# A change to a kernel

A Trainium2 kernel in raw Bass. Each change is traced through the code before it is run; then its result is given, and at the end why.

## The inputs

From the reference program:

~~~python
D_MODEL = 1024
BATCH = 1
SEQ = 512
DEPTH = 1
HEAD_DIM = 64
ATTN_HEADS = 8
ATTN_W = ATTN_HEADS * HEAD_DIM
CONV_W = 256
MEM_HEADS = 4
MEM_W = MEM_HEADS * HEAD_DIM
MIX_W = ATTN_W + CONV_W + MEM_W
N_MEM = 256
DILATED_PATTERNS = ((128, 1), (512, 4), (2048, 16))
ROPE_THETA = 500000.0
ROT_DIM = HEAD_DIM // 4
CONV_K = 31
FFN_CONV_K = 3
D_FF = 2816
IN_COLS = 3 * ATTN_W + 2 * CONV_W + MEM_W
SPLITS = (ATTN_W, 2 * ATTN_W, 3 * ATTN_W, 3 * ATTN_W + 2 * CONV_W)
NORM_EPS = 1e-6
NEG_INF = -1e30
DEPTH_2 = 2
FOX_HEADS = 8
NSA_HEADS = 8
NSA_KV_HEADS = 2
NSA_GROUP = NSA_HEADS // NSA_KV_HEADS
CMP_BLOCK = 32
CMP_STRIDE = 16
CMP_HIDDEN = 4 * HEAD_DIM
SEL_BLOCK = 64
SEL_TOPK = 16
WINDOW = 512
Q_BLOCK = 128
ROPE_DIM = HEAD_DIM // 4
D_FF_2 = 4 * D_MODEL
RMS_EPS = 1e-6
FORGET_BIAS_INIT = 3.0
FORCE_SCORE = 1e6
NEG_BIG = -1e30
FOX_W = FOX_HEADS * HEAD_DIM
NSA_W = NSA_HEADS * HEAD_DIM
KV_W = NSA_KV_HEADS * HEAD_DIM
D_IN = sum(SPLITS_2)
def setup_inputs(seed=0):
    out = dict(first_inputs(seed))
    for name, value in second_inputs(seed + 1).items():
        if name != "x":
            out[name + "_2"] = value
    return out
def setup_inputs(seed=0):
    import zlib
    import numpy as np
    out = dict(_drawn_inputs(seed))
    spreads = {}
    factors = {'mix_norm_g': 6.98,
     'mem_norm_g': 8.0,
     'q_norm_g': 8.0,
     'k_norm_g': 8.0,
     'mq_norm_g': 8.0,
     'mk_norm_g': 8.0,
     'conv_dw_b': 4.167,
     'conv_ln_g': 6.126,
     'conv_ln_b': 7.287,
     'ffn_norm_g': 3.717,
     'ffn_dw_b': 3.722,
     'norm_mix_2': 7.44,
     'b_forget_2': 5.378,
     'cmp_pos_2': 8.0,
     'cmp_b1_2': 8.0,
     'cmp_b2_2': 8.0,
     'norm_mlp_2': 3.831,
     'norm_final_2': 2.867}
    for name, (base, spread) in spreads.items():
        noise = np.random.default_rng([zlib.crc32(name.encode()), seed]).standard_normal(out[name].shape)
        drawn = base * np.exp(spread * noise) if base else spread * noise
        out[name] = __import__('jax').numpy.asarray(drawn.astype(out[name].dtype))
    for name, factor in factors.items():
        out[name] = (out[name] * factor).astype(out[name].dtype)
    return out
~~~

## The kernel

This version passes the check below. Parts that the changes do not touch are left out, as marked.

~~~python
import numpy as np
import concourse.bass as bass
from concourse import mybir
from contextlib import ExitStack
P = 128
S = 512
D = 1024
DC = D // P
HD = 64
NMEM = 256
CONV_K, CONV_W = 31, 256
HALO = CONV_K // 2
FF1, FF2 = 2816, 4096
LAYERS = 2
CMP_LEN, CMP_STEP = 32, 16
NCMP = (S - CMP_LEN) // CMP_STEP + 1
EPS = 1e-6
BIG = 1e30
TT = S // P
RING = 3
B_IN1, B_OUT1, B_UP1, B_DOWN1 = 0, 22, 30, 74
DOWN1_BLOCKS = 3
B_L = B_DOWN1 + DC * DOWN1_BLOCKS
IN1_ORDER = [("ga", 0), ("gg", 0), ("ga", 1), ("gg", 1), ("q", 0), ("v", 0), ("q", 1), ("v", 1), ("q", 2), ("v", 2),
             ("q", 3), ("v", 3), ("k", 0), ("km", 0), ("k", 1), ("km", 1), ("k", 2), ("vm", 0), ("k", 3), ("qm", 0),
             ("qm", 1), ("vm", 1)]
IN1_TAPS = [0] * 4 + [1] * 11 + [2] * 9
IN2, TURNS, GATES, BOTH, OUT2, UPDOWN = 0, 7, 31, 47, 55, 63
LAYER_BLOCKS = UPDOWN + 64
NBLOCKS = B_L + LAYERS * LAYER_BLOCKS
_PAR = [("mix_g", 8), ("mem_g", 8), ("ffn_g", 8), ("q_g", 1), ("k_g", 1), ("mq_g", 1), ("mk_g", 1),
        ("conv_w", 2 * CONV_K), ("conv_b", 2), ("ln_g", 2), ("ln_b", 2), ("ffn_w", 44 * 3),
        ("ffn_b", 44), ("inv_freq", 1), ("eps", 1), ("eps64", 1), ("norm_final", 8)]
for _l in range(LAYERS):
    _PAR += [(f"norm_mix{_l}", 8), (f"norm_mlp{_l}", 8), (f"fgate_b{_l}", 1), (f"pos_k{_l}", 16),
             (f"pos_v{_l}", 16), (f"b1_k{_l}", 2), (f"b1_v{_l}", 2), (f"b2_k{_l}", 1), (f"b2_v{_l}", P),
             (f"w2_k{_l}", 2 * P), (f"w2_v{_l}", P)]
PAR, _at = {}, 0
for _n, _w in _PAR:
    PAR[_n] = (_at, _w)
    _at += _w
NPAR = _at
def build(nc, xT, memT, positions, wstream, params, fconst, bconst, lncount, trig2, out):
    dt = mybir.dt
    f32, f32r, bf16 = dt.float32, dt.float32r, dt.bfloat16
    ALU, ACT, AX = mybir.AluOpType, mybir.ActivationFunctionType, mybir.AxisListType
    ctx = ExitStack()
    with ctx:
        KIB = 1024
        base = 16512
        def at(name, shape, dtype, offset):
            return nc.alloc_sbuf_tensor_at(name, [P, *shape], dtype, offset=base + offset)
        def sem(name):
            return ctx.enter_context(nc.semaphore(name))
# ... lines 55 to 60 left out
        R = 84 * KIB
        T = R + 88 * KIB
# ... lines 63 to 66 left out
        km = at("km", [2, 2, NMEM], f32, R + 36 * KIB)
# ... lines 68 to 93 left out
        qb = at("qb", [4, S], f32, R + 32 * KIB)
        ksw = at("ksw", [2, 2, S], f32, R + 40 * KIB)
        vsw = at("vsw", [2, TT, P], f32, R + 48 * KIB)
        kc = at("kc", [2, NCMP], f32, R + 52 * KIB)
# ... lines 98 to 120 left out
        sq = at("sq", [2, S], f32, T)
        rt = at("rt", [S], f32, T + 4 * KIB)
        ri = at("ri", [S], f32, T + 6 * KIB)
        tmp = at("tmp", [3, S], f32, T + 8 * KIB)
# ... lines 125 to 134 left out
        Q = T + 16 * KIB
# ... lines 136 to 143 left out
        cols = at("cols", [4, 64], f32, Q + 32)
        cmpc = at("cmpc", [4, TT, 8], f32, Q + 32 + 1024)
        assert base + Q + 64 + 1024 + 512 <= nc.sbuf_usable_end
        ident, rot, headmean, mean1024, mean256 = (fc[:, i * P:(i + 1) * P] for i in range(5))
# ... lines 148 to 152 left out
        def pcol(name, i=0, n=1):
            a = PAR[name][0] + i
            return par[:, a:a + n]
        ps = [ctx.enter_context(nc.psum_tensor(f"bank{i}", [P, S], f32)) for i in range(8)]
        w_loaded = [sem(f"w_loaded{i}") for i in range(RING)]
        zero_set, w_rounded, w_split, blocks_done = sem("zero_set"), sem("w_rounded"), sem("w_split"), sem("blocks_done")
        x_loaded = [sem(f"x_loaded{n}") for n in range(4)]
        mem_loaded, par_loaded, mask_loaded, pos_loaded, lnc_loaded = (
            sem(n) for n in ("mem_loaded", "par_loaded", "mask_loaded", "pos_loaded", "lnc_loaded"))
        norm_sq, norm_sum, norm_rt, norm_full, norm_hi, norm_lo = (
            sem(n) for n in ("norm_sq", "norm_sum", "norm_rt", "norm_full", "norm_hi", "norm_lo"))
        norm_acc, norm_ri, norm_row = sem("norm_acc"), sem("norm_ri"), sem("norm_row")
        act_took, dve_took, dve_chain, act_chain = (
            sem(n) for n in ("act_took", "dve_took", "dve_chain", "act_chain"))
        qk_sq, qk_sum, qk_rt = sem("qk_sq"), sem("qk_sum"), sem("qk_rt")
        rotated, roped, v_turned, v_kept = sem("rotated"), sem("roped"), sem("v_turned"), sem("v_kept")
        trig_angle, trig_ready = sem("trig_angle"), sem("trig_ready")
        scored, row_min, row_exp, p_turned, p_kept, pv_done, o_kept = (
            sem(n) for n in ("scored", "row_min", "row_exp", "p_turned", "p_kept", "pv_done", "o_kept"))
        conv_taps, ln_sum, ln_centred, ln_sq, ln_rt, ln_full, ln_hi, ln_lo = (
            sem(n) for n in ("conv_taps", "ln_sum", "ln_centred", "ln_sq", "ln_rt", "ln_full", "ln_hi", "ln_lo"))
        o_turned, o_hi, o_lo = sem("o_turned"), sem("o_hi"), sem("o_lo")
        ff_lin, ff_silu, ff_full, ff_hi, ff_lo = (
            sem(n) for n in ("ff_lin", "ff_silu", "ff_full", "ff_hi", "ff_lo"))
        mix_full, mix_rounded, mix_split = sem("mix_full"), sem("mix_rounded"), sem("mix_split")
        fg_turned, fg_abs, fg_exp, fg_log, fg_cum, fg_parts = (
            sem(n) for n in ("fg_turned", "fg_abs", "fg_exp", "fg_log", "fg_cum", "fg_parts"))
# ... lines 180 to 184 left out
        tiles, taken = [], {"act": 0, "dve": 0}
        TAKER = {"q": "dve", "k": "dve", "qm": "dve", "km": "dve", "v": "act", "vm": "act", "ga": "dve",
                 "gg": "act", "add": "dve", "fg": "dve", "fu": "dve", "cp": "act", "kz": "act",
                 "gate": "act", "qr": "act", "kr": "act", "cmp": "act", "w1": "act", "sig": "act",
                 "fox": "dve", "nsa": "dve", "relu": "act"}
        def tile(kind, i, block, n, bank=None):
            who = TAKER[kind]
            taken[who] += 1
            tiles.append((kind, i, block, n, len(tiles) % 4 if bank is None else bank, who, taken[who]))
            return len(tiles) - 1
        IN1 = []
# ... lines 196 to 204 left out
        LIN = []
# ... lines 206 to 222 left out
        def filled(t):
            return tiles[t][2] + tiles[t][3]
        def took(t):
            return (act_took if tiles[t][5] == "act" else dve_took), tiles[t][6]
        NORM_AFTER = {2: OUT1, 3: DN1, 4: LIN[0]["out"], 5: LIN[0]["down1"], 6: LIN[1]["out"], 7: LIN[1]["down1"]}
        NORM_G = {0: "mix_g", 1: "mem_g", 2: "ffn_g", 3: "norm_mix0", 4: "norm_mlp0", 5: "norm_mix1",
                  6: "norm_mlp1", 7: "norm_final"}
        U1 = [("b1", h, t) for h in range(8) for t in range(TT)] + [("mem", h, t) for h in range(4) for t in range(TT)]
        UF = [("fox", h, t) for h in range(8) for t in range(TT)]
        UN = [(k, h, t) for k in ("sel", "win") for h in range(8) for t in range(TT)]
# ... lines 233 to 238 left out
        NU = len(units)
        def width(u):
            kind, _, t = units[u][:3]
            return S if kind == "b1" else NMEM if kind == "mem" else P * (t + 1)
        def turn_bank(u1, c):
            return (u1 + c) % 3 if c < 3 else c
        LN_AT, TURN_AT = 33, (38, 40, 42, 44)
        LIN_OF = {FIRST["fox", l]: l for l in range(LAYERS)}
        RUNS = [(RING, B_L + TURNS), (B_L + TURNS + 24, B_L + LAYER_BLOCKS + TURNS),
# ... lines 248 to 250 left out
        def _(sp):
# ... lines 252 to 255 left out
            sp.dma_start(mem_x[:, :, :], memT).then_inc(mem_loaded, 16)
            def load(slot, b, unsplit_before=False):
                if unsplit_before:
                    sp.wait_ge(blocks_done, b + (1 - RING))
                else:
                    sp.wait_ge(w_split, b + (1 - RING))
                sp.dma_start(w_raw[:, slot, :], wstream[b]).then_inc(w_loaded[slot], 16)
            for b0, b1 in RUNS:
                with sp.Fori(0, (b1 - b0) // RING) as turn:
# ... lines 265 to 273 left out
        def _(pool):
            def split(slot, loads, b, first=False):
                pool.wait_ge(w_loaded[slot], loads * 16)
                if not first:
                    pool.wait_ge(blocks_done, b + (1 - RING))
                nc.gpsimd.tensor_tensor(w_hi[:, slot, :], w_raw[:, slot, :], zeros,
                                        ALU.add).then_inc(w_rounded, 1)
                pool.wait_ge(w_rounded, b + 1)
                nc.gpsimd.tensor_tensor(w_lo[:, slot, :], w_raw[:, slot, :], w_hi[:, slot, :].bitcast(f32),
                                        ALU.subtract).then_inc(w_split, 1)
# ... lines 284 to 306 left out
        def _(pe):
# ... lines 308 to 328 left out
            def linear_w1(t):
                kind, n, block_, _, bank, _, _ = tiles[t]
                pe.wait_ge(*took(last_on_bank[bank]))
                last_on_bank[bank] = t
                for c in range(16):
                    b_, j = block_ + c // 8, c % 8
                    if j == 0:
                        pe.wait_ge(w_split, b_ + 1)
                    mm = nc.tensor.matmul(ps[bank][:, 0:2 * NCMP], w_raw[:, b_ % RING, j * P:(j + 1) * P],
                                          cmp_g[:, n // 2, c * 2 * NCMP:(c + 1) * 2 * NCMP], start=c == 0, stop=c == 15)
                    if j == 7:
                        mm.then_inc(blocks_done, 1)
# ... lines 341 to 354 left out
            def norm_spread(n, cols_=S):
                pe.wait_ge(norm_ri, n + 1)
                for t in range(cols_ // P):
                    col = ri[:, t:t + 1]
                    mm = nc.tensor.matmul(ps[7][:, t * P:(t + 1) * P], bass.AP(col.tensor, col.offset, [col.ap[0], [0, P]]),
                                          ident, start=True, stop=True)
                mm.then_inc(norm_row, 1)
            def norm(n):
                norm_mean(n)
                norm_spread(n)
            def linear_pair(ta, tb, ready):
                for c in range(DC):
                    linear(ta, hn_hi, hn_lo, S, DC, ready, part=(c, c + 1))
                    linear(tb, hn_hi, hn_lo, S, DC, part=(c, c + 1))
            def turn_tile(src, bank, n, rows=P):
                for t in range(n):
                    mm = nc.tensor.transpose(ps[bank][:, t * rows:(t + 1) * rows], src[0:rows, t * P:(t + 1) * P],
                                             ident[0:rows, 0:rows])
                return mm
            def rotate(n, src, cols_=S):
                if n:
                    pe.wait_ge(roped, n)
                nc.tensor.matmul(ps[5][:, 0:cols_], rot, src, start=True, stop=True).then_inc(rotated, 1)
            def turn_out(src, bank):
                for t in range(TT):
                    mm = nc.tensor.transpose(ps[bank][:, t * P:(t + 1) * P], src[:, t, :], ident)
                mm.then_inc(o_turned, 1)
            def attend(u0, u1, gates_from=None, gate_tiles=()):
                for i in range(u0, u1 + 4):
# ... lines 384 to 438 left out
                    if gates_from is not None and i >= u1:
                        c = i - u1
                        if c == 3:
                            pe.wait_ge(*took(gate_tiles[-1]))
                        turn_out(oa[:, :, c * P:(c + 1) * P], turn_bank(u1, c))
            def between1(i):
# ... lines 445 to 463 left out
                        mm = nc.tensor.transpose(ps[3][:, t * P:(t + 1) * P], o1[:, t, c * P:(c + 1) * P], ident)
                    mm.then_inc(o_turned, 1)
            def compressed(u0, n):
                t, step = n // 8, n % 8
                done = TT * LIN_OF[u0] + t
                if step == 1:
                    if t == 0:
                        pe.wait_ge(cmp_kept, 2 * (LIN_OF[u0] + 1))
                        pe.wait_ge(*took(last_on_bank[3]))
                    else:
                        pe.wait_ge(c_o, done)
                    nc.tensor.matmul(ps[3][:, 0:8 * NCMP], identb, cmask[:, t, :], start=True, stop=False)
                    for slot in range(8):
                        mm = nc.tensor.matmul(ps[3][:, slot * NCMP:(slot + 1) * NCMP], qb[:, slot % 4, t * P:(t + 1) * P],
                                              kc[:, slot // 4, :], start=False, stop=slot == 7)
                    mm.then_inc(c_scored, 1)
                if step == 4:
                    pe.wait_ge(c_prob, done + 1)
                    for g in range(2):
                        mm = nc.tensor.transpose(ps[3][:, g * P:(g + 1) * P],
                                                 cprob[:, 4 * g:4 * g + 4, :].rearrange("p a b -> p (a b)"), ident)
                    mm.then_inc(c_turned, 1)
                if step == 6:
                    pe.wait_ge(c_kept, done + 1)
                    for g in range(2):
                        mm = nc.tensor.matmul(ps[3][:, g * 256:(g + 1) * 256], cprobT[:, g * P:(g + 1) * P],
                                              vbd[:, g, :], start=True, stop=True)
                    mm.then_inc(c_pv, 1)
            def turn_outputs(n0, sources):
                for n, src in enumerate(sources):
                    k = n0 + n
                    if n >= 2:
                        pe.wait_ge(o_lo, k - 1)
                    for t in range(TT):
                        mm = nc.tensor.transpose(ps[4 + n % 2][:, t * P:(t + 1) * P], src[:, t, :], ident)
                    mm.then_inc(o_turned, 1)
            pe.wait_ge(par_loaded, 32)
            norm(0)
            qk, rope_n, v_n = {}, {}, {}
            for t in IN1:
                k = tiles[t][0]
                if k in ("q", "k", "qm", "km"):
                    qk[t] = len(qk)
                if k in ("q", "k"):
                    rope_n[t] = len(rope_n)
                if k in ("v", "vm"):
                    v_n[t] = len(v_n)
            for i in range(len(IN1) + 2):
                if i < len(IN1):
                    t = IN1[i]
                    if tiles[t][0] in ("km", "vm"):
                        linear(t, mn_hi, mn_lo, NMEM, DC, (norm_lo, DC) if tiles[t][:2] == ("km", 0) else None)
                    elif i == 0:
                        linear_pair(t, IN1[1], (norm_lo, 0))
                        norm_mean(1, NMEM)
                    elif i == 2:
                        linear(t, hn_hi, hn_lo, S, DC, part=(0, 2))
                        norm_spread(1, NMEM)
                        linear(t, hn_hi, hn_lo, S, DC, part=(2, DC))
                    elif i > 2:
                        linear(t, hn_hi, hn_lo, S, DC)
                if 0 <= i - 1 < len(IN1):
                    t = IN1[i - 1]
                    kind, w = tiles[t][0], NMEM if tiles[t][0] in ("km", "vm") else S
                    if t in qk:
                        pe.wait_ge(qk_sq, qk[t] + 1)
                        if qk[t]:
                            pe.wait_ge(qk_rt, qk[t])
                        nc.tensor.matmul(ps[4][:, 0:w], headmean, sq[:, qk[t] % 2, 0:w], start=True,
                                         stop=True).then_inc(qk_sum, 1)
                    if t in v_n:
                        pe.wait_ge(*took(t))
                        if v_n[t]:
                            pe.wait_ge(v_kept, v_n[t])
                        turn_tile(vt1[:, v_n[t] % 2, :], 6, w // P).then_inc(v_turned, 1)
                if 0 <= i - 2 < len(IN1) and IN1[i - 2] in rope_n:
                    t = IN1[i - 2]
                    pe.wait_ge(*took(t))
                    rotate(rope_n[t], tmp[:, rope_n[t] % 2, :])
            pe.wait_ge(dve_took, tiles[IN1_LAST["dve"]][6])
            pe.wait_ge(act_took, tiles[IN1_LAST["act"]][6])
            pe.wait_ge(v_kept, len(v_n))
            pe.wait_ge(roped, len(rope_n))
            attend(0, len(U1))
            pe.wait_ge(p_kept, len(U1))
            pe.wait_ge(o_kept, len(U1))
            turn_outputs(4, [o1[:, :, c * P:(c + 1) * P] for c in (4, 5)])
            pe.wait_ge(o_lo, 4)
            linear(OUT1[0], mix_hi, mix_lo, S, DC, part=(0, 4))
            pe.wait_ge(ln_lo, 2)
# ... lines 554 to 564 left out
            for l in range(LAYERS):
# ... lines 566 to 569 left out
                for i in range(len(jobs) + 2):
# ... lines 571 to 580 left out
                    if 0 <= i - 1 < len(jobs):
                        t = jobs[i - 1]
                        kind = tiles[t][0]
                        if kind in ("qr", "kr"):
                            pe.wait_ge(*took(t))
                            rotate(roped_n, tmp[:, roped_n % 2, :])
                            roped_n += 1
                        if kind == "v":
                            pe.wait_ge(*took(t))
                            pe.wait_ge(v_kept, v_done)
                            turn_tile(sq[:, v_done % 2, :], 6, TT).then_inc(v_turned, 1)
                            v_done += 1
                        if kind == "gate":
                            pe.wait_ge(*took(t))
                            turn_tile(fgs[:, :], 4, TT, 32).then_inc(fg_turned, 1)
                    if 0 <= i - 2 < len(jobs) and tiles[jobs[i - 2]][0] == "gate":
                        pe.wait_ge(fg_log, l + 1)
# ... lines 598 to 600 left out
                        mm.then_inc(fg_cum, 1)
                pe.wait_ge(*took(ph["cmp"][1]))
                pe.wait_ge(fg_parts, l + 1)
                for g in range(2):
# ... lines 605 to 607 left out
                mm.then_inc(cmp_out, 1)
                pe.wait_ge(*took(ph["cmp"][3]))
                pe.wait_ge(v_kept, v_done)
                for g in range(2):
# ... lines 612 to 617 left out
                nc.tensor.matmul(ps[5][:, 0:2 * NCMP], rot, t1[:, 0:2 * NCMP], start=True,
                                 stop=True).then_inc(cmp_rot, 1)
                for n in (0, 1, 2):
                    pe.wait_ge(*took(last_on_bank[n]))
                pe.wait_ge(cmp_kept, 2 * (l + 1))
                pe.wait_ge(v_kept, v_done)
# ... lines 624 to 650 left out
        def _(act):
            A = nc.scalar.activation
# ... lines 653 to 655 left out
            def norm(n, src, hi, cols_=S):
                for c in range(DC):
# ... lines 658 to 663 left out
                    elif n:
                        act.wait_ge(norm_sum, n)
                    A(sq[:, c % 2, 0:cols_], src[:, c, :], ACT.Square).then_inc(norm_sq, 1)
                act.wait_ge(norm_sum, n + 1)
                if n == 0:
                    act.wait_ge(par_loaded, 32)
                A(rt[:, 0:cols_ // P], ps[7][:, 0:cols_ // P], ACT.Sqrt, bias=pcol("eps")).then_inc(norm_rt, 1)
                if hi is None:
                    return
                for c in range(DC):
                    act.wait_ge(norm_full, DC * n + c + 1)
                    A(hi[:, c, :], tmp[:, c % 3, 0:cols_], ACT.Copy).then_inc(norm_hi, 1)
            def attend(u0, u1, gates_from=None, gate_tiles=()):
                for i in range(u0, u1 + 2):
# ... lines 678 to 682 left out
                    if g is not None and g >= 0 and (i - gates_from) % 4 == 0:
                        t = gate_tiles[g]
                        act.wait_ge(blocks_done, filled(t))
                        if g == 0:
                            act.wait_ge(pv_done, gates_from)
                        A(sg[:, g, :], ps[3][:, :], ACT.Exp, scale=-1.0).then_inc(act_took, 1)
                    j = i - 2
                    if j >= u0:
                        w = width(j)
                        act.wait_ge(p_turned, j + 1)
                        A(pT[:, j % 3, 0:w], ps[4 + j % 2][:, 0:w], ACT.Copy).then_inc(p_kept, 1)
                    if i < u1:
                        kind, w = units[i][0], width(i)
                        act.wait_ge(row_min, i + 1)
                        src = srow[:, i % 2, :] if kind == "b1" else ps[i % 3][:, 0:w]
                        A(prow[:, i % 3, 0:w], src, ACT.Exp, scale=-1.0, bias=cols[:, 0, i % 64:i % 64 + 1],
                          accum_out=cols[:, 1, i % 64:i % 64 + 1]).then_inc(row_exp, 1)
            def between1(i):
                if i == LN_AT + 2:
                    for c in range(2):
                        act.wait_ge(ln_centred, c + 1)
                        A(sqc[:, c, :], conv_acc[:, c, :], ACT.Square).then_inc(ln_sq, 1)
                if i == LN_AT + 4:
                    act.wait_ge(ln_sum, 2)
                    A(lnr[:, :], ps[3][:, :], ACT.Sqrt, bias=pcol("eps")).then_inc(ln_rt, 1)
                if i - 1 in TURN_AT:
                    c = TURN_AT.index(i - 1)
                    act.wait_ge(o_turned, c + 1)
                    A(mix_hi[:, c, :], ps[3][:, :], ACT.Copy).then_inc(o_hi, 1)
            def compressed(u0, n):
                t, step = n // 8, n % 8
                done = TT * LIN_OF[u0] + t
                if step == 3:
# ... lines 716 to 718 left out
                    A(cprob[:, :, 0:NCMP], crow[:, 0:8 * NCMP].rearrange("p (h n) -> p h n", h=8), ACT.Exp,
                      scale=-1.0).then_inc(c_exp, 1)
                if step == 5:
                    act.wait_ge(c_turned, done + 1)
                    if t:
                        act.wait_ge(c_pv, done)
                    A(cprobT[:, :], ps[3][:, 0:256], ACT.Copy).then_inc(c_kept, 1)
            def keep_turned(n0, dests, banks):
                for n, d in enumerate(dests):
                    act.wait_ge(o_turned, n0 + n + 1)
                    A(d, ps[banks[n]][:, :], ACT.Copy).then_inc(o_hi, 1)
            norm(0, x, hn_hi)
            act.dma_start(lnc[:, :, :], lncount).then_inc(lnc_loaded, 16)
            act.dma_start(bc[:, :], bconst).then_inc(mask_loaded, 16)
            act.wait_ge(mem_loaded, 16)
            norm(1, mem_x, mn_hi, NMEM)
            act.wait_ge(trig_angle, 1)
            A(sin1[:, :], angle[:, 0, :], ACT.Sin).then_inc(trig_ready, 1)
            A(cos1[:, :], angle[:, 1, :], ACT.Sin).then_inc(trig_ready, 1)
            e_of, v_of, e, v = {}, {}, 0, 0
            for t in IN1:
                if tiles[t][0] in ("q", "k", "qm", "km"):
                    e_of[t] = e; e += 1
                if tiles[t][0] in ("v", "vm"):
                    v_of[t] = v; v += 1
            last_normed = None
            for i in range(len(IN1) + 1):
                if i < len(IN1):
                    t = IN1[i]
                    kind, _, _, _, bank = tiles[t][:5]
                    w = NMEM if kind in ("km", "vm") else S
                    act.wait_ge(blocks_done, filled(t))
                    if t in e_of:
                        if e_of[t] >= 2:
                            act.wait_ge(qk_sum, e_of[t] - 1)
                        A(sq[:, e_of[t] % 2, 0:w], ps[bank][:, 0:w], ACT.Square).then_inc(qk_sq, 1)
                    elif t in v_of:
                        if v_of[t] >= 2:
                            act.wait_ge(v_turned, v_of[t] - 1)
                        A(vt1[:, v_of[t] % 2, 0:w], ps[bank][:, 0:w], ACT.Copy).then_inc(act_took, 1)
                    elif kind == "gg":
                        if tiles[t][1]:
                            act.wait_ge(*took(IN1[i - 3]))
                        A(tmp[:, 2, :], ps[bank][:, :], ACT.Sigmoid).then_inc(act_took, 1)
                if i >= 1:
                    t = IN1[i - 1]
                    kind, idx = tiles[t][:2]
                    w = NMEM if kind in ("km", "vm") else S
                    if t in e_of:
                        act.wait_ge(qk_sum, e_of[t] + 1)
                        if last_normed is not None:
                            act.wait_ge(*took(last_normed))
                        last_normed = t
                        q_like = kind in ("q", "qm")
                        A(rt[:, 0:w], ps[4][:, 0:w], ACT.Sqrt, scale=64.0 if q_like else 1.0,
                          bias=pcol("eps64" if q_like else "eps")).then_inc(qk_rt, 1)
                    if t in v_of:
                        act.wait_ge(v_turned, v_of[t] + 1)
                        d = (v1[:, :, idx * P:(idx + 1) * P] if kind == "v" else vm[:, :, idx * P:(idx + 1) * P])
                        A(d, ps[6][:, 0:w].rearrange("p (t n) -> p t n", n=P), ACT.Copy).then_inc(v_kept, 1)
            attend(0, len(U1))
            for c in range(2):
                act.wait_ge(ln_full, c + 1)
                A(lny[:, c, :], lny[:, c, :], ACT.Silu, bias=pcol("ln_b", c)).then_inc(act_chain, 1)
                act.wait_ge(act_chain, c + 1)
                A(mix_hi[:, 4 + c, :], lny[:, c, :], ACT.Copy).then_inc(ln_hi, 1)
            keep_turned(4, [mix_hi[:, c, :] for c in (6, 7)], (4, 5))
            norm(2, x, hn_hi)
            for j in range(22):
                for k in range(2):
# ... lines 789 to 793 left out
                    A(yrow[:, (2 * j + k) % 4, :], ps[tiles[t][4]][:, :], ACT.Identity, scale=pcol("ffn_w", 3 * ch + 1),
                      bias=pcol("ffn_b", ch)).then_inc(ff_lin, 1)
                act.wait_ge(*took(UP1[2 * j]))
                A(yrow[:, (2 * j) % 4, :], yrow[:, (2 * j) % 4, :], ACT.Silu).then_inc(ff_silu, 1)
                act.wait_ge(ff_full, j + 1)
                A(hid1_hi[:, j, :], tmp[:, j % 3, :], ACT.Copy).then_inc(ff_hi, 1)
            roped_n, v_done, turned = 8, 6, 6
            for l in range(LAYERS):
# ... lines 802 to 806 left out
                for i in range(len(jobs) + 1):
                    if i < len(jobs):
# ... lines 809 to 815 left out
                        elif kind == "cp":
                            A(qa[:, idx, :], src[:, :], ACT.Copy, scale=-0.125).then_inc(act_took, 1)
                        elif kind == "kz":
                            A(ka[0:64, idx, 0, :], src[0:64, :], ACT.Copy)
                            A(ka[64:128, idx, 1, :], src[64:128, :], ACT.Copy).then_inc(act_took, 1)
                        elif kind == "v":
                            vi = v_done + idx
                            act.wait_ge(v_turned, vi - 1)
                            A(sq[:, vi % 2, :], src[:, :], ACT.Copy).then_inc(act_took, 1)
                        elif kind == "gate":
                            A(fgs[0:32, :], src[0:32, :], ACT.Identity, bias=par[0:32, PAR[f"fgate_b{l}"][0]:PAR[f"fgate_b{l}"][0] + 1]).then_inc(act_took, 1)
                        elif kind in ("qr", "kr"):
                            rn = roped_n + idx + (4 if kind == "kr" else 0)
                            act.wait_ge(roped, rn - 1)
                            A(tmp[:, rn % 2, :], src[:, :], ACT.Copy,
                              scale=-0.125 if kind == "qr" else 1.0).then_inc(act_took, 1)
                        elif kind == "cmp":
                            if idx:
# ... lines 834 to 838 left out
                    if i >= 1:
                        t = jobs[i - 1]
                        kind, idx = tiles[t][:2]
                        if kind == "v":
                            vi = v_done + idx
                            act.wait_ge(v_turned, vi + 1)
                            d = va[:, :, idx * P:(idx + 1) * P] if idx < 4 else vsw[:, idx - 4, :, :]
                            A(d, ps[6][:, :].rearrange("p (t n) -> p t n", n=P), ACT.Copy).then_inc(v_kept, 1)
                        if kind == "gate":
                            act.wait_ge(fg_abs, l + 1)
                            A(z32[:, 2, :, :], z32[:, 1, :, :], ACT.Exp, scale=-1.0).then_inc(fg_exp, 1)
                roped_n += 6
                v_done += 6
# ... lines 852 to 856 left out
                for m in range(DC):
                    act.wait_ge(mix_full, DC * l + m + 1)
                    A(mx_hi[:, m, :], tmp[:, m % 3, :], ACT.Copy).then_inc(mix_rounded, 1)
                norm(4 + 2 * l, x, hn_hi)
                for half in range(2):
                    for i, t in enumerate(ph[f"up{half}"]):
# ... lines 863 to 867 left out
                        A(tmp[:, n % 3, :], ps[tiles[t][4]][:, :], ACT.Relu).then_inc(act_took, 1)
                        act.wait_ge(*took(t))
                        A(hid_hi[:, i, :], tmp[:, n % 3, :], ACT.Square).then_inc(ff_hi, 1)
            norm(7, x, None)
# ... lines 872 to 876 left out
        def _(dve):
            V = nc.vector
            chain = [0]
            def link(ins):
                chain[0] += 1
                ins.then_inc(dve_chain, 1)
                dve.wait_ge(dve_chain, chain[0])
            def norm_add(n, c, cols_=S):
                dve.wait_ge(norm_sq, DC * n + c + 1)
                if c > 1:
                    dve.wait_ge(norm_acc, (DC - 2) * n + c - 1)
                V.tensor_tensor(acc[:, 0:cols_], sq[:, 0, 0:cols_] if c == 1 else acc[:, 0:cols_],
                                sq[:, c % 2, 0:cols_], ALU.add).then_inc(norm_acc, 1)
            def norm(n, src, hi, lo, cols_=S):
                dve.wait_ge(norm_rt, n + 1)
                V.reciprocal(ri[:, 0:cols_ // P], rt[:, 0:cols_ // P]).then_inc(norm_ri, 1)
                dve.wait_ge(norm_row, n + 1)
                for c in range(DC + 1):
                    if c < DC:
# ... lines 896 to 898 left out
                        V.scalar_tensor_tensor(out=d, in0=src[:, c, :], scalar=pcol(NORM_G[n], c), in1=ps[7][:, 0:cols_],
                                               op0=ALU.mult, op1=ALU.mult).then_inc(norm_full if hi is not None else out_full, 1)
                    if c and hi is not None:
                        dve.wait_ge(norm_full, DC * n + c)
                        dve.wait_ge(norm_hi, DC * n + c)
                        V.tensor_tensor(lo[:, c - 1, :], tmp[:, (c - 1) % 3, 0:cols_], hi[:, c - 1, :].bitcast(f32),
                                        ALU.subtract).then_inc(norm_lo, 1)
            taps = [0]
            def conv_tap():
                n = taps[0]
                if n == 2 * CONV_K:
                    return
                taps[0] += 1
                c, k = n % 2, n // 2
                src, w = conv_in[:, c, k:k + S], pcol("conv_w", c * CONV_K + k)
                if k == 0:
                    ins = V.tensor_scalar(conv_acc[:, c, :], src, w, pcol("conv_b", c), ALU.mult, ALU.add)
                else:
                    dve.wait_ge(conv_taps, n - 1)
                    ins = V.scalar_tensor_tensor(out=conv_acc[:, c, :], in0=src, scalar=w, in1=conv_acc[:, c, :],
                                                 op0=ALU.mult, op1=ALU.add)
                ins.then_inc(conv_taps, 1)
            def between1(i):
                if i < LN_AT:
                    conv_tap()
                if i == LN_AT + 1:
                    dve.wait_ge(ln_sum, 1)
                    for c in range(2):
                        V.tensor_tensor(conv_acc[:, c, :], conv_acc[:, c, :], ps[3][:, :], ALU.subtract).then_inc(ln_centred, 1)
# ... lines 928 to 964 left out
            def attend(u0, u1, gates_from=None, gate_tiles=()):
                for i in range(u0, u1 + 4):
                    g = None if gates_from is None else (i - gates_from - 1) // 4 - 1
                    if g is not None and 0 <= g < len(gate_tiles) - 1:
                        quarter = (i - gates_from - 1) % 4
                        if quarter == 0:
                            dve.wait_ge(*took(gate_tiles[g]))
                            link(V.tensor_scalar(sg[:, g, :], sg[:, g, :], 1.0, None, ALU.add))
                        part = slice(quarter * P, (quarter + 1) * P)
# ... lines 974 to 1011 left out
            def keep_turned(n0, pairs, banks):
                for n, (hi, lo) in enumerate(pairs):
                    dve.wait_ge(o_hi, n0 + n + 1)
                    V.tensor_tensor(lo, ps[banks[n]][:, :], hi.bitcast(f32), ALU.subtract).then_inc(o_lo, 1)
            def add_residual(ts_, n=None):
                for m, t in enumerate(ts_):
                    dve.wait_ge(blocks_done, filled(t))
                    V.tensor_tensor(x[:, m, :], ps[tiles[t][4]][:, :], x[:, m, :], ALU.add).then_inc(dve_took, 1)
                    if n is not None and m >= 2:
                        norm_add(n, m - 1)
# ... lines 1022 to 1027 left out
            TWO_PI = 2 * np.pi
# ... lines 1029 to 1031 left out
            MAGIC = 12582912.0
            PI = 3.1415925
# ... lines 1034 to 1048 left out
            for c in range(1, DC - 1):
                norm_add(1, c, NMEM)
            norm(1, mem_x, mn_hi, mn_lo, NMEM)
            V.memset(km[64:128, :, 0, :], 0.0)
            V.memset(km[0:64, :, 1, :], 0.0)
            V.memset(conv_in[:, :, 0:HALO], 0.0)
            V.memset(conv_in[:, :, HALO + S:], 0.0)
            normed, roped_n = [], 0
            for t in IN1:
                if tiles[t][0] in ("q", "k", "qm", "km"):
                    normed.append(t)
            rope_list = [t for t in normed if tiles[t][0] in ("q", "k")]
            for i in range(len(IN1) + 2):
                if i == 3:
                    dve.wait_ge(trig_ready, 2)
                    V.memset(k1[64:128, :, 0, :], 0.0)
                    link(V.memset(k1[0:64, :, 1, :], 0.0))
                if i < len(IN1) and tiles[IN1[i]][0] == "gg":
                    dve.wait_ge(*took(IN1[i]))
                    c = tiles[IN1[i]][1]
                    V.tensor_tensor(conv_in[:, c, HALO:HALO + S], ps[tiles[IN1[i - 1]][4]][:, :], tmp[:, 2, :],
                                    ALU.mult).then_inc(dve_took, 1)
                if 0 <= i - 1 < len(IN1) and IN1[i - 1] in normed:
                    t = IN1[i - 1]
                    kind, idx, _, _, bank = tiles[t][:5]
                    w = NMEM if kind == "km" else S
                    e = normed.index(t)
                    dve.wait_ge(qk_rt, e + 1)
                    link(V.reciprocal(ri[:, 0:w], rt[:, 0:w]))
                    src = ps[bank]
                    def scaled(d, rows, g):
                        return V.scalar_tensor_tensor(out=d, in0=src[rows, 0:w], scalar=g, in1=ri[rows, 0:w],
                                                      op0=ALU.mult, op1=ALU.mult)
                    everyone = slice(0, P)
                    if kind == "q":
                        scaled(tmp[:, rope_list.index(t) % 2, :], everyone, neg_g[:, 0:1]).then_inc(dve_took, 1)
                    elif kind == "k":
                        scaled(tmp[:, rope_list.index(t) % 2, :], everyone, pcol("k_g")).then_inc(dve_took, 1)
                    elif kind == "qm":
                        scaled(qm[:, idx, :], everyone, neg_g[:, 1:2]).then_inc(dve_took, 1)
                    else:
                        g_ = PAR["mk_g"][0]
                        scaled(km[0:64, idx, 0, :], slice(0, 64), par[0:64, g_:g_ + 1])
                        scaled(km[64:128, idx, 1, :], slice(64, 128), par[64:128, g_:g_ + 1]).then_inc(dve_took, 1)
                for _ in range(IN1_TAPS[i]):
                    conv_tap()
                if 0 <= i - 2 < len(IN1) and IN1[i - 2] in rope_list:
                    t = IN1[i - 2]
                    kind, idx = tiles[t][:2]
                    n = rope_list.index(t)
                    a_ = tmp[:, n % 2, :]
                    dve.wait_ge(*took(t))
                    if n:
                        dve.wait_ge(roped, n)
                    link(V.tensor_tensor(t1[:, :], a_, cos1[:, :], ALU.mult))
                    dve.wait_ge(rotated, n + 1)
                    link(V.tensor_tensor(a_, ps[5][:, :], sin1[:, :], ALU.mult))
                    if kind == "q":
                        V.tensor_tensor(q1[:, idx, :], t1[:, :], a_, ALU.add).then_inc(roped, 1)
                    else:
# ... lines 1109 to 1119 left out
            for j in range(22):
                for k in range(2):
# ... lines 1122 to 1126 left out
                    V.scalar_tensor_tensor(out=y[:, 0:S - 1], in0=src[:, 1:S], scalar=pcol("ffn_w", 3 * ch + 2),
                                           in1=y[:, 0:S - 1], op0=ALU.mult, op1=ALU.add).then_inc(dve_took, 1)
                dve.wait_ge(*took(UP1[2 * j + 1]))
                dve.wait_ge(ff_silu, j + 1)
                V.tensor_tensor(tmp[:, j % 3, :], yrow[:, (2 * j) % 4, :], yrow[:, (2 * j + 1) % 4, :],
# ... lines 1132 to 1138 left out
            for l in range(LAYERS):
# ... lines 1140 to 1151 left out
                for i in range(len(jobs) + 2):
                    if i < len(jobs) and tiles[jobs[i]][0] == "cmp":
                        kv = tiles[jobs[i]][1]
                        dve.wait_ge(*took(jobs[i]))
                        for g in range(2):
                            src = cmp_t[:, g, 0:1]
# ... lines 1158 to 1266 left out
def _blocks(w, chunks=8):
    k, m = w.shape
    kc_, mt_ = k // P, m // P
    w = w.reshape(kc_, P, mt_, P).transpose(2, 1, 0, 3)
    pad = -kc_ % 8
    if pad:
        w = np.concatenate([w, np.zeros((mt_, P, pad, P), w.dtype)], axis=2)
    return w.reshape(mt_, P, (kc_ + pad) // 8, 1024).transpose(0, 2, 1, 3).reshape(-1, P, 1024)
# ... lines 1275 to 1309 left out
    def put(name, a):
        at, w = PAR[name]
        par[:a.shape[0], at:at + w] = a
    def chunks(v):
        return v.reshape(-1, P).T
# ... lines 1315 to 1346 left out
def _inv_freq():
    f = np.float32
    return np.power(f(500000.0), -np.arange(0, 16, 2, dtype=f) / f(16)).astype(f)
# ... lines 1350 to 1357 left out
    headmean = (p[:, None] // HD == p[None, :] // HD).astype(f) / HD
    tri = (np.arange(S)[None, :] >= p[:, None]).astype(f)
    end = np.arange(NCMP) * CMP_STEP + CMP_LEN - 1
# ... lines 1361 to 1384 left out
def kernel(**inputs):
# ... lines 1386 to 1397 left out
    aps = [nc.dram_tensor(n, a.shape, mybir.dt.from_np(a.dtype), kind="ExternalInput").ap() for n, a in arrays.items()]
    out = nc.dram_tensor("out", (P, DC, S), mybir.dt.float32, kind="ExternalOutput").ap()
    build(nc, *aps, out)
    got = run_bass_kernel_spmd(nc, [arrays], core_ids=[0]).results[0]["out"]
    return np.ascontiguousarray(got.transpose(1, 0, 2).reshape(D, S).T)[None]
~~~

## The check

Each version is built for the chip and then run in the instruction-level simulator with its race detector on. The run must end, and the outputs must be finite and agree with the reference within bounds. A version can fail by a data race, a semaphore race, a deadlock, NaN or inf, wrong values, a read of memory that it has not written, or a refusal by the build. The simulator fills memory that was never written with NaN and refuses most reads of bytes that still belong to an earlier tile.

## Change 1, to the kernel above

~~~diff
--- before.py
+++ after.py
@@ -24,7 +24,7 @@
 IN1_ORDER = [("ga", 0), ("gg", 0), ("ga", 1), ("gg", 1), ("q", 0), ("v", 0), ("q", 1), ("v", 1), ("q", 2), ("v", 2),
              ("q", 3), ("v", 3), ("k", 0), ("km", 0), ("k", 1), ("km", 1), ("k", 2), ("vm", 0), ("k", 3), ("qm", 0),
              ("qm", 1), ("vm", 1)]
-IN1_TAPS = [0] * 4 + [1] * 11 + [2] * 9
+IN1_TAPS = [0] * 4 + [2] * 20 + [0]
 IN2, TURNS, GATES, BOTH, OUT2, UPDOWN = 0, 7, 31, 47, 55, 63
 LAYER_BLOCKS = UPDOWN + 64
 NBLOCKS = B_L + LAYERS * LAYER_BLOCKS
@@ -164,7 +164,8 @@
         norm_acc, norm_ri, norm_row = sem("norm_acc"), sem("norm_ri"), sem("norm_row")
         act_took, dve_took, dve_chain, act_chain = (
             sem(n) for n in ("act_took", "dve_took", "dve_chain", "act_chain"))
-        qk_sq, qk_sum, qk_rt = sem("qk_sq"), sem("qk_sum"), sem("qk_rt")
+        qk_sq, qk_sum, qk_rt, qk_ri, qk_row = (
+            sem(n) for n in ("qk_sq", "qk_sum", "qk_rt", "qk_ri", "qk_row"))
         rotated, roped, v_turned, v_kept = sem("rotated"), sem("roped"), sem("v_turned"), sem("v_kept")
         trig_angle, trig_ready = sem("trig_angle"), sem("trig_ready")
         scored, row_min, row_exp, p_turned, p_kept, pv_done, o_kept = (
@@ -473,9 +474,9 @@
                     else:
                         pe.wait_ge(c_o, done)
                     nc.tensor.matmul(ps[3][:, 0:8 * NCMP], identb, cmask[:, t, :], start=True, stop=False)
-                    for slot in range(8):
-                        mm = nc.tensor.matmul(ps[3][:, slot * NCMP:(slot + 1) * NCMP], qb[:, slot % 4, t * P:(t + 1) * P],
-                                              kc[:, slot // 4, :], start=False, stop=slot == 7)
+                    for pair in range(4):
+                        both = ps[3][:, 0:8 * NCMP].rearrange("p (g s n) -> p g s n", g=2, s=4)[:, :, pair, :]
+                        mm = nc.tensor.matmul(both, qb[:, pair, t * P:(t + 1) * P], kc[:, :, :], start=False, stop=pair == 3)
                     mm.then_inc(c_scored, 1)
                 if step == 4:
                     pe.wait_ge(c_prob, done + 1)
@@ -508,7 +509,8 @@
                     rope_n[t] = len(rope_n)
                 if k in ("v", "vm"):
                     v_n[t] = len(v_n)
-            for i in range(len(IN1) + 2):
+            qk_order = list(qk)
+            for i in range(len(IN1) + 3):
                 if i < len(IN1):
                     t = IN1[i]
                     if tiles[t][0] in ("km", "vm"):
@@ -529,15 +531,29 @@
                         pe.wait_ge(qk_sq, qk[t] + 1)
                         if qk[t]:
                             pe.wait_ge(qk_rt, qk[t])
-                        nc.tensor.matmul(ps[4][:, 0:w], headmean, sq[:, qk[t] % 2, 0:w], start=True,
-                                         stop=True).then_inc(qk_sum, 1)
+                        for c in range(w // P):
+                            mm = nc.tensor.matmul(ps[4][:, 2 * c:2 * c + 2], sq[:, qk[t] % 2, c * P:(c + 1) * P],
+                                                  headmean[:, 0:P:HD], start=True, stop=True)
+                        mm.then_inc(qk_sum, 1)
                     if t in v_n:
                         pe.wait_ge(*took(t))
                         if v_n[t]:
                             pe.wait_ge(v_kept, v_n[t])
                         turn_tile(vt1[:, v_n[t] % 2, :], 6, w // P).then_inc(v_turned, 1)
-                if 0 <= i - 2 < len(IN1) and IN1[i - 2] in rope_n:
+                if 0 <= i - 2 < len(IN1) and IN1[i - 2] in qk:
                     t = IN1[i - 2]
+                    e, w = qk[t], NMEM if tiles[t][0] == "km" else S
+                    pe.wait_ge(qk_ri, e + 1)
+                    if e:
+                        pe.wait_ge(*took(qk_order[e - 1]))
+                    for c in range(w // P):
+                        col = ri[:, 8 * (e % 2) + 2 * c:8 * (e % 2) + 2 * c + 2]
+                        mm = nc.tensor.matmul(ps[7][:, c * P:(c + 1) * P],
+                                              bass.AP(col.tensor, col.offset, [col.ap[0], [1, 2], [0, HD]]), ident,
+                                              start=True, stop=True)
+                    mm.then_inc(qk_row, 1)
+                if 0 <= i - 3 < len(IN1) and IN1[i - 3] in rope_n:
+                    t = IN1[i - 3]
                     pe.wait_ge(*took(t))
                     rotate(rope_n[t], tmp[:, rope_n[t] % 2, :])
             pe.wait_ge(dve_took, tiles[IN1_LAST["dve"]][6])
@@ -741,7 +757,6 @@
                     e_of[t] = e; e += 1
                 if tiles[t][0] in ("v", "vm"):
                     v_of[t] = v; v += 1
-            last_normed = None
             for i in range(len(IN1) + 1):
                 if i < len(IN1):
                     t = IN1[i]
@@ -766,11 +781,11 @@
                     w = NMEM if kind in ("km", "vm") else S
                     if t in e_of:
                         act.wait_ge(qk_sum, e_of[t] + 1)
-                        if last_normed is not None:
-                            act.wait_ge(*took(last_normed))
-                        last_normed = t
+                        if e_of[t] >= 2:
+                            act.wait_ge(qk_ri, e_of[t] - 1)
                         q_like = kind in ("q", "qm")
-                        A(rt[:, 0:w], ps[4][:, 0:w], ACT.Sqrt, scale=64.0 if q_like else 1.0,
+                        n8 = 2 * w // P
+                        A(rt[:, 8 * (e_of[t] % 2):8 * (e_of[t] % 2) + n8], ps[4][:, 0:n8], ACT.Sqrt, scale=64.0 if q_like else 1.0,
                           bias=pcol("eps64" if q_like else "eps")).then_inc(qk_rt, 1)
                     if t in v_of:
                         act.wait_ge(v_turned, v_of[t] + 1)
@@ -1058,7 +1073,7 @@
                 if tiles[t][0] in ("q", "k", "qm", "km"):
                     normed.append(t)
             rope_list = [t for t in normed if tiles[t][0] in ("q", "k")]
-            for i in range(len(IN1) + 2):
+            for i in range(len(IN1) + 3):
                 if i == 3:
                     dve.wait_ge(trig_ready, 2)
                     V.memset(k1[64:128, :, 0, :], 0.0)
@@ -1070,14 +1085,17 @@
                                     ALU.mult).then_inc(dve_took, 1)
                 if 0 <= i - 1 < len(IN1) and IN1[i - 1] in normed:
                     t = IN1[i - 1]
+                    e, n8 = normed.index(t), 4 if tiles[t][0] == "km" else 8
+                    dve.wait_ge(qk_rt, e + 1)
+                    V.reciprocal(ri[:, 8 * (e % 2):8 * (e % 2) + n8], rt[:, 8 * (e % 2):8 * (e % 2) + n8]).then_inc(qk_ri, 1)
+                if 0 <= i - 2 < len(IN1) and IN1[i - 2] in normed:
+                    t = IN1[i - 2]
                     kind, idx, _, _, bank = tiles[t][:5]
                     w = NMEM if kind == "km" else S
-                    e = normed.index(t)
-                    dve.wait_ge(qk_rt, e + 1)
-                    link(V.reciprocal(ri[:, 0:w], rt[:, 0:w]))
+                    dve.wait_ge(qk_row, normed.index(t) + 1)
                     src = ps[bank]
                     def scaled(d, rows, g):
-                        return V.scalar_tensor_tensor(out=d, in0=src[rows, 0:w], scalar=g, in1=ri[rows, 0:w],
+                        return V.scalar_tensor_tensor(out=d, in0=src[rows, 0:w], scalar=g, in1=ps[7][rows, 0:w],
                                                       op0=ALU.mult, op1=ALU.mult)
                     everyone = slice(0, P)
                     if kind == "q":
@@ -1092,8 +1110,8 @@
                         scaled(km[64:128, idx, 1, :], slice(64, 128), par[64:128, g_:g_ + 1]).then_inc(dve_took, 1)
                 for _ in range(IN1_TAPS[i]):
                     conv_tap()
-                if 0 <= i - 2 < len(IN1) and IN1[i - 2] in rope_list:
-                    t = IN1[i - 2]
+                if 0 <= i - 3 < len(IN1) and IN1[i - 3] in rope_list:
+                    t = IN1[i - 3]
                     kind, idx = tiles[t][:2]
                     n = rope_list.index(t)
                     a_ = tmp[:, n % 2, :]
~~~

### Trace

1. The diff, hunk by hunk.
 - `IN1_TAPS`: 24 entries summing to 29 become 25 entries summing to 40. It sets when DVE reads `conv_in` and writes `conv_acc`, under `conv_taps`.
 - Two new semaphores: `qk_ri`, `qk_row`.
 - `compressed` step 1: eight matmuls become four, reading `qb` and `kc` into bank 3.
 - PE IN1 loop: 25 trips. The head mean goes to bank 4 in two columns per 128 tokens; a new spread reads `ri` and writes bank 7; `rotate` moves from i-2 to i-3.
 - ACT: the square root covers 8 or 4 columns in slots of `rt`. The wait on `took(last_normed)` is replaced by `qk_ri`.
 - DVE: 25 trips; reciprocal at i-1, `scaled` at i-2 reading bank 7, rope at i-3.

2. Tap count. `conv_tap` returns at `2 * CONV_K` = 62. Formerly 29 + 33 (`i < LN_AT`) = 62. Now 40 + 33 = 73, capped at 62, and all taps finish before LN. The list has 25 entries for `range(len(IN1) + 3)` = 25 trips, so the index stays in range.

3. Timing of the first taps. Assuming IN1 follows `IN1_ORDER` (its construction is left out, though `linear_pair(t, IN1[1])` agrees), positions 0 to 3 are ga0, gg0, ga1, gg1, and q0 is at 4. DVE queue by hand:
 - i=1: gg0 writes `conv_in[:, 0, HALO:HALO + S]`, `dve_took` 1.
 - i=3: `dve.wait_ge(trig_ready, 2)`, memset, `link(V.memset(k1[0:64...]))`, which waits on `dve_chain`. Then `dve.wait_ge(*took(IN1[3]))` (an ACT semaphore), then gg1 writes `conv_in[:, 1, HALO:HALO + S]`, `dve_took` 2. `IN1[2]` is ga, so it is not in `normed`. Zero taps.
 - i=4: `IN1[4]` is q, not gg. `IN1[3]` is not in `normed`, `IN1[2]` is not in `normed`, and i-3=1 is not in `rope_list`. Two taps follow.

4. Does anything order tap 1 after the gg1 write? Tap n=0 has c=0, k=0 and reads `conv_in[:, 0, 0:512]`. Its writer at i=1 and the halo memsets precede the `link` of i=3. Tap n=1 has c=1, k=0 and reads `conv_in[:, 1, 0:512]`, including columns 15 to 511 that gg1 wrote. For k == 0 the branch is the `tensor_scalar` one, with no `dve.wait_ge(conv_taps, n - 1)`. Between the gg1 write and this read stand only tap 0 and no wait at all. The increment of `dve_took` to 2 is waited on by nobody on DVE in that stretch.

5. How it was covered before. With one tap at i=4, only tap 0 ran there. Tap 1 ran at i=5, after `link(V.reciprocal(...))` for q0, whose `dve_chain` wait stood behind gg1's completion. The change removes that cover twice: tap 1 moves to i=4, and the linked reciprocal is gone.

6. Is a same-engine read after write with one instruction between really unordered? The Trainium skill's Vector engine page says the DRAIN does not make such a read safe. It also says that one intervening op removed the staleness in measurement, so silicon might return right values. That is a measurement, not a stated ordering, and the check uses a race detector. The kernel itself waits at exactly this distance: tap n depends on tap n-2 and takes `dve.wait_ge(conv_taps, n - 1)` with tap n-1 in between. `norm` likewise waits on `norm_full` for its own earlier write. The pair in step 4 has no such edge.

7. Head mean. `out[s, g] = sum_p sq[p, s] * headmean[p, 64g]` gives the mean of head g per token. Columns 2c and 2c+1 for c=0..3 fill 8 columns (4 for `km`). Bank 4 is rewritten only after `qk_rt >= qk[t]`. Values are right.

8. Spread. The stationary pattern `[1, 2], [0, HD]` names 128 columns, column m holding head m // 64. Against `ident`, row m column n is `ri[n, head]`, which is the wanted layout. Bank 7 of e is written after `took(qk_order[e - 1])`, so its DVE reader of e-1 is finished; for e=0 `qk_ri >= 1` follows DVE's norm(1) reads on its in-order queue. DVE reads one PSUM and... `scaled` has `in0=src` in PSUM and now `in1=ps[7]` in PSUM as well.

9. Is that last point legal? `src = ps[bank]` and `in1=ps[7][rows, 0:w]` are both tensor inputs from PSUM. The PSUM page says a VectorE instruction may take at most one tensor input from PSUM; a second is read as zeros on the chip, with no error reported. The old `in1=ri` was SBUF. `norm` uses `in0=src[:, c, :]` from SBUF, so it is no precedent. The other printed DVE instructions that read `ps[...]` take a single PSUM tensor. Whether the builder refuses this is not stated: the page describes a silent hardware behaviour. If the simulator models it, q and k become zero and values go wrong; if the build enforces it, refusal comes first.

10. Slots. `rt` slot e%2 is rewritten after `qk_ri >= e - 1`, the reciprocal of e-2. `ri` slot e%2 is rewritten at pos(e)+1, while `scaled` of e-2, which waited `qk_row >= e - 1`, ran at pos(e-2)+2. Positions 12, 13, 14, 15, 16, 18, 19, 20 keep pos(e) at least pos(e-2)+2, so it is earlier.

11. Rope. `tmp[n % 2]` is written by `scaled` at trip 2n+6; rope n-2 ran at 2n+3 and had waited `rotated`. Closed by that wait for PE's read, and for rope n-2's own last read by the `roped` wait of rope n-1 at trip 2n+5. Last rope: k3 at 18, trip 21.

12. Deadlock. PE at trip i needs tile i-4 taken; its spread was issued at trip i-2. `qk_ri` for position i-2 needs only PE work of trip i-1 or earlier. `dve_took` keeps its order ga0, ga1, q0 onward. No cycle.

13. `compressed`. The view (g s n) at s=`pair` picks slots s and 4+s, matching `qb[:, slot % 4]` and `kc[:, slot // 4]`. Extents are 2 x 31 on both sides, inside 248 columns already written by the `identb` matmul. Same sums.

14. Weighing. Two faults stand: the unordered `conv_in` read at trip 4, present on every schedule, and the double PSUM input of `scaled`. The second would come first only if the build rejects it, which no line supports; as wrong values it would appear after trip 4's race, since the first `scaled` is at trip 6. The forecast is a data race reported on `conv_in[:, 1, :]` between the gg1 product and tap 1, with a build refusal as the main rival.

Verdict before the run: it fails with a data race (chance of passing: 14 in 100).

### Result

The version was refused by the build.

~~~text
AssertionError: matmul: the stationary operand (lhsT) lowers to [[512, 128], [1, 2], [0, 64]], which must be a [K, M] pattern with exactly one free dimension (got 3 dims including the partition dim); slice or rearrange lhsT so its free dims merge (the compiler back end: "RHS AP can only have one free dimension")
  line 1418, in kernel: build(nc, *aps, out)
  line 307, in build: @block.tensor
  line 551, in _: mm = nc.tensor.matmul(ps[7][:, c * P:(c + 1) * P],
~~~

## Trying a fix

The message refuses the stationary operand of the spread in the PE IN1 loop. The rows of `ri` are 512 elements apart over 128 partitions; `[1, 2], [0, 64]` are two free dims, added by the change's `bass.AP`, and steps 1 and 0 cannot merge. Step 8 checked its 128 columns, not its form. A repair must give the stationary operand a one-dim pattern. Two matmuls do so: `[0, HD]` of one column into its own 64 partitions of bank 7, keeping the narrow reciprocal. `norm_spread` already has one free dim. Two faults stand behind it: step 9's double PSUM input, where the row can first reach SBUF (the destination can hold it), and step 4's tap, which needs a wait that covers its product, such as one on its `dve_took` count, or an explicit drain.

~~~diff
--- before.py
+++ after.py
@@ -548,8 +548,10 @@
                         pe.wait_ge(*took(qk_order[e - 1]))
                     for c in range(w // P):
-                        col = ri[:, 8 * (e % 2) + 2 * c:8 * (e % 2) + 2 * c + 2]
-                        mm = nc.tensor.matmul(ps[7][:, c * P:(c + 1) * P],
-                                              bass.AP(col.tensor, col.offset, [col.ap[0], [1, 2], [0, HD]]), ident,
-                                              start=True, stop=True)
+                        for h in range(2):
+                            at_ = 8 * (e % 2) + 2 * c + h
+                            col = ri[:, at_:at_ + 1]
+                            mm = nc.tensor.matmul(ps[7][h * HD:(h + 1) * HD, c * P:(c + 1) * P],
+                                                  bass.AP(col.tensor, col.offset, [col.ap[0], [0, HD]]), ident,
+                                                  start=True, stop=True)
                     mm.then_inc(qk_row, 1)
                 if 0 <= i - 3 < len(IN1) and IN1[i - 3] in rope_n:
@@ -928,4 +930,5 @@
                 src, w = conv_in[:, c, k:k + S], pcol("conv_w", c * CONV_K + k)
                 if k == 0:
+                    dve.wait_ge(*took(IN1[2 * c]))
                     ins = V.tensor_scalar(conv_acc[:, c, :], src, w, pcol("conv_b", c), ALU.mult, ALU.add)
                 else:
@@ -1096,5 +1099,6 @@
                     src = ps[bank]
                     def scaled(d, rows, g):
-                        return V.scalar_tensor_tensor(out=d, in0=src[rows, 0:w], scalar=g, in1=ps[7][rows, 0:w],
+                        link(V.tensor_copy(d, ps[7][rows, 0:w]))
+                        return V.scalar_tensor_tensor(out=d, in0=src[rows, 0:w], scalar=g, in1=d,
                                                       op0=ALU.mult, op1=ALU.mult)
                     everyone = slice(0, P)
~~~

Each stationary pattern now has 64 columns in one free dim, and the two outputs fill all 128 partitions of bank 7. The linked copy precedes the in-place product, so one PSUM input remains and `dve_took` keeps its counts. Taps 0 and 1 wait for counts already issued on DVE, so no cycle arises. The risks are the output starting at partition 64, the strided output in `compressed`, and left-out users of these buffers; they seem smaller than the closed faults. Chance of passing: 77 in 100.

The patched version passed the check.

The run confirms that the build takes the one-column patterns and the output starting at partition 64, and that the values agree; nothing ran on a chip. The refusal is cured. No run tested the copy into `d` or the tap wait alone. Every `scaled` now has a linked `tensor_copy` of `w` columns before it, where the first kernel had a linked reciprocal of `w` columns. The square root and the reciprocal stay narrow, but DVE handles as many columns as before the change, and twice for `km`. One pattern per head is also not the only repair: 128 columns laid out in SBUF beforehand would form one free dimension too. The wait of tap 0 adds nothing to the `link` of trip 3. `took(IN1[2 * c])` rests on the left-out construction of `IN1`.

## Why change 1 failed

The rule that decides, for a matmul without `perf_mode=DoubleRow`, comes from the message: lhsT must be a `[K, M]` pattern "with exactly one free dimension". The build stops at that assertion, before any run. The version of change 1 is refused, so no program exists and nothing reaches a chip.

Before the change nothing in this loop needed such an operand: the `headmean` product already spread each head's mean over its 64 partitions, and `ri` was read by DVE straight from SBUF. The one hand-built operand of the printed code, `[col.ap[0], [0, P]]` in `norm_spread`, repeats a single column.

The trace in hindsight. Step 8 went wrong. It computed which values the pattern `[1, 2], [0, HD]` names and passed it as "the wanted layout", without testing whether a stationary operand may have two free dimensions. Comparing it with the operand in `norm_spread` would have shown that the shape had no precedent as lhsT in the printed code.

Step 14 allowed that a refusal by the build would come before the `conv_in` race, but the only refusal it weighed was of `scaled`, another instruction. Having passed the operand in step 8, it forecast the race and missed the refusal that came.

The two other faults named were not shown by a run of their own, since the refusal came first and the patched version changes all three places at once. Steps 3 to 5: the patched version adds `dve.wait_ge(*took(IN1[2 * c]))` for k == 0. Step 3 gives the gg1 product `dve_took` 2; that wait covers it if `IN1[2]` carries the count 2, as it does when tiles are created in that order. Step 9: the patched version copies the row of bank 7 into `d` and reads `in1=d` from SBUF, so one PSUM input remains.

To carry over. When a change hand-builds an access pattern for a matmul's stationary operand, merge its free dimensions on paper: a step-1 dimension over a step-0 repeat stays two, and without `perf_mode=DoubleRow` the builder accepts only one.
